# A change to a kernel

A Trainium2 kernel in raw Bass. Each change is traced through the code before it is run; then its result is given, and at the end why.

## The inputs

From the reference program:

~~~python
D_MODEL = 1024
BATCH = 1
SEQ = 128
DEPTH = 2
DEC_BATCH = 1
DEC_SEQ = 256
PAST_LEN = 128
GRID_W = 64
EPS = 1e-6
ATT_HEADS = 8
ATT_KV_HEADS = 2
HEAD_DIM = 64
ATT_GROUP = ATT_HEADS // ATT_KV_HEADS
ATT_W = ATT_HEADS * HEAD_DIM
KV_W = ATT_KV_HEADS * HEAD_DIM
ATT_COLS = ATT_W + 2 * KV_W
WINDOW = 128
BLK = 128
ROPE_BASE = 10000.0
RW_HEADS = 4
RW_HD = 64
RW_W = RW_HEADS * RW_HD
RW_W_RANK = 32
RW_A_RANK = 32
RW_G_RANK = 64
RW_COLS = 3 * RW_W + RW_W_RANK + RW_A_RANK + RW_G_RANK
RW_DECAY_SCALE = 0.606531
RW_GN_EPS = 64e-5
SSD_HEADS = 4
SSD_HD = 64
SSD_W = SSD_HEADS * SSD_HD
SSD_GROUPS = 2
SSD_STATE = 64
SSD_CONV_K = 3
SSD_CONV_DIM = SSD_W + 2 * SSD_GROUPS * SSD_STATE
SSD_CHUNK = 128
SSD_COLS = SSD_W + SSD_CONV_DIM + SSD_HEADS
IN_COLS = ATT_COLS + RW_COLS + SSD_COLS
MIX_W = ATT_W + RW_W + SSD_W
N_EXPERTS = 16
N_GROUPS = 4
EXP_PER_GROUP = N_EXPERTS // N_GROUPS
TOP_K = 2
D_FF = 256
MOE_BLK = 128
kernel_name = 'hybrid_diffusion_prefix_trunk_step'
~~~

The reference program's inputs, by name, type and shape:

~~~text
x_prompt: float32 [1, 128, 1024]
x_sample: float32 [1, 256, 1024]
cache_k: float32 [1, 2, 128, 2, 64]
cache_v: float32 [1, 2, 128, 2, 64]
state_rwkv: float32 [1, 2, 2, 4, 64, 64]
state_ssd: float32 [1, 2, 2, 4, 64, 64]
c: float32 [1, 1024]
c_ctx: float32 [1024]
w_mod: float32 [2, 1024, 6144]
b_mod: float32 [2, 6144]
norm1_w: float32 [2, 1024]
norm2_w: float32 [2, 1024]
w_in: float32 [2, 1024, 2436]
w_out: float32 [2, 1024, 1024]
q_norm_w: float32 [2, 64]
k_norm_w: float32 [2, 64]
attn_sink: float32 [2, 8]
rw_mu: float32 [2, 2, 896]
rw_w0: float32 [2, 2, 256]
rw_w_up: float32 [2, 2, 32, 256]
rw_a0: float32 [2, 2, 256]
rw_a_up: float32 [2, 2, 32, 256]
rw_g_up: float32 [2, 64, 256]
rw_k_k: float32 [2, 256]
rw_k_a: float32 [2, 256]
rw_r_k: float32 [2, 4, 64]
rw_ln_w: float32 [2, 256]
rw_ln_b: float32 [2, 256]
ssd_conv_w: float32 [2, 3, 512]
ssd_conv_b: float32 [2, 512]
ssd_dt_bias: float32 [2, 2, 4]
ssd_a_log: float32 [2, 2, 4]
ssd_d: float32 [2, 4]
ssd_norm_w: float32 [2, 256]
router_w: float32 [1024, 16]
router_bias: float32 [16]
exp_gate: float32 [2, 16, 1024, 256]
exp_up: float32 [2, 16, 1024, 256]
exp_down: float32 [2, 16, 256, 1024]
~~~

## The kernel

This version passes the check below. Parts that the changes do not touch are left out, as marked.

~~~python
import concourse.bass as bass
from concourse import mybir
from contextlib import ExitStack
DEPTH = 2
P = 128
D = 1024
KT = D // P
TILES = 3
COL = [0, P + 1, 2 * P + 1]
W = 3 * P + 1
LAT = COL[1]
TILE_COLUMNS = [(0, LAT), (LAT, COL[2]), (COL[2], W)]
# ... lines 13 to 29 left out
STORED = EXPERTS - HELD
# ... lines 31 to 51 left out
        for place in MOD_PLACES:
# ... lines 53 to 59 left out
    for at in [(m, x) for m in range(DEPTH) for x in MOD_PLACES]:
# ... lines 61 to 73 left out
RW_BATCHES = [(0, 0), (0, 1), (1, 0), (2, 1), (2, 0), (1, 1)]
# ... lines 75 to 110 left out
        for n, step in enumerate(RW_STEPS):
# ... lines 112 to 117 left out
    for step in recurrence(5):
# ... lines 119 to 127 left out
def columns(names):
    at, out = 0, {}
# ... lines 130 to 158 left out
def psum_plan():
    plan = []
    def g(consumer, *key):
        plan.append((key, consumer))
    def fill(l, place):
        for step in modulation_steps(l, place):
            g("a" if step[0] == "mod" else "v", *step)
    for l in range(DEPTH):
# ... lines 167 to 197 left out
        for step, t in ATT_STEPS:
# ... lines 199 to 210 left out
        for step, b in RW_ORDER:
            if step == "products":
                for half in range(2):
                    g("v", "g4", l, b, half)
# ... lines 215 to 229 left out
            elif step[:5] == "cross":
                for m in (b, b + 1):
                    g("v", "cross", l, m, int(step[-1]))
# ... lines 233 to 235 left out
                g("v", "tt", l, b, 0)
                g("a", "tt", l, b + 1, 0)
            elif step == "merge1":
                g("v", "tt", l, b, 1)
                g("a", "tt", l, b + 1, 1)
# ... lines 241 to 252 stand in the diff
            elif step == "output":
                for d in range(2):
                    g("v", "y", l, b, d)
                if b:
                    g("v", "yS", l, b)
# ... lines 258 to 286 left out
        for half in range(2):
# ... lines 288 to 327 left out
        for step, b in HELD_STEPS:
# ... lines 329 to 340 left out
    for key, _ in plan:
# ... lines 342 to 363 left out
def homes_of(stream, plan):
    order_of = {key: n for n, (key, _) in enumerate(plan)}
    last, number = [None] * len(HOMES), [0] * len(HOMES)
    home, before, count, early = [], [], [], set()
    was_lent = False
    for n, (where, _) in enumerate(stream):
        kind = where[0]
        wide = kind == "expert" and where[2] < EXPERTS
        key = stream[n][1]
        at = order_of[key[:3] + (0,) if key[0] == "out" else key]
# ... lines 374 to 405 left out
        last[i] = n
    loads = []
    for n, (where, _) in enumerate(stream):
        if n not in early:
            loads.append(n)
        after = []
# ... lines 412 to 422 left out
    for l in range(DEPTH):
        first = [n for n in loads if stream[n][0][:2] == ("expert", l) and
                 (HOMES[home[n]][0] in ("sq", "hT", "ring") if before[n] is None else stream[before[n]][0][0] == "fixed")]
        at = sorted(loads.index(n) for n in first)
        assert at == list(range(at[0], at[0] + len(at)))
        loads[at[0]:at[0] + len(at)] = sorted(first, key=lambda n: (free_at(n), n))
        more = [n for n in loads if stream[n][0][:2] == ("expert", l) and stream[n][0][2] >= EXPERTS]
        loads = [n for n in loads if n not in more]
        at = loads.index(next(n for n in loads if stream[n][0] == ("expert", l, STORED, 0)))
# ... lines 432 to 434 left out
def program(nc, a):
# ... lines 436 to 440 left out
    with ctx:
# ... lines 442 to 445 left out
        def shaped(ap, *dims):
            names = [f"d{i}" for i in range(len(dims))]
            sizes = {k: v for k, v in zip(names[1:], dims[1:])}
            return ap.rearrange(f"p ({' '.join(names)}) -> p {' '.join(names)}", **sizes)
# ... lines 450 to 490 left out
        def carve(base, *dims):
            n = 1
            for x in dims:
                n *= x
            assert base[1] + n <= base[2], (base, dims)
            ap = base[0][:, base[1]:base[1] + n]
            base[1] += n
            return shaped(ap, *dims) if len(dims) > 1 else ap
# ... lines 499 to 505 left out
        S = [[carve(rw, 4, 64) for _ in range(2)] for _ in range(2)]
# ... lines 507 to 522 left out
        diag = [carve(lent, 8, P) for _ in range(2)]
        att_cols = carve(lent, 3 * 64)
        v_tm = y_rw.rearrange("p k n -> p (k n)")[:, 0:TILES * P].rearrange("p (t n) -> p t n", t=TILES)
        tail = [u_flat, 0, 13 * (W + 2)]
        probsT = carve(tail, 3, 8, P)
        tail[1] = tail[2] - 4 * W
        assert tail[1] >= 3 * 8 * P
        conv = carve(tail, 4, W)
        rw2 = [arena, reuse, AREN]
        tail = [u_flat, 0, 13 * (W + 2)]
        spare = [tmp, 0, 2 * W]
        g4 = [carve(rw2, 4, 4, 64) for _ in RW_BATCHES]
# ... lines 535 to 538 left out
        cs = carve(lent, W)
        lora_at = LAYER_COLS["lora"][0]
        dt_t = small[:, lora_at:lora_at + W]
        neg_a = small[:, lora_at + W:lora_at + W + 4]
        r_rhs = carve(spare, 4, 64)
# ... lines 544 to 551 stand in the diff
        ss = [ring, KEPT * ITEM, SLOTS * ITEM]
        le = carve(ss, 8, W)
        ce = carve(ss, 8, 2 * P)
        decay_in = carve(ss, 4, 4)
        chunk_decay = carve(ss, 2, 4)
# ... lines 557 to 575 left out
        hidT = [carve(mo, P) for _ in range(2)]
# ... lines 577 to 579 left out
        arena_homes = [carve(mo, ITEM) for _ in range(ARENA_HOMES)]
# ... lines 581 to 595 left out
        held = [carve(at_o, 512) for _ in range(HELD)]
# ... lines 597 to 606 left out
        def bc(ap, dim, n):
            ap = ap.unsqueeze(dim)
            shape = list(ap.shape)
            shape[dim] = n
            return ap.broadcast_to(shape)
# ... lines 612 to 617 left out
        for key, consumer in plan:
            count[consumer] += 1
            read_no[key] = count[consumer]
        psum_filled = sem("psum_filled")
# ... lines 622 to 624 left out
        def open_bank(pe, *key):
            n = index[key]
            assert n == opened[0], (key, plan[opened[0]])
            opened[0] += 1
            if n >= 8:
                old, consumer = plan[n - 8]
                pe.wait_ge(psum_read[consumer], read_no[old])
            return banks[n % 8]
# ... lines 633 to 636 left out
        def filled(eng, *key):
            eng.wait_ge(psum_filled, index[key] + 1)
            return banks[index[key] % 8]
        def read(*key):
            consumer = plan[index[key]][1]
            released[consumer] += 1
            assert read_no[key] == released[consumer], key
            return psum_read[consumer]
        def taken(eng, *key):
            eng.wait_ge(psum_read[plan[index[key]][1]], read_no[key])
# ... lines 647 to 722 left out
        more_xb_loaded = [[sem(f"xb_loaded_{l}_{b}") for b in range(EXPERTS, BLOCKS)] for l in range(DEPTH)]
        more_ready = [[sem(f"more_weights_ready_{l}_{i}") for i in range(2 * EXPERT_ITEMS)] for l in range(DEPTH)]
        share_ready = sem("share_ready")
        y_written = [sem(f"y_written{i}") for i in range(3)]
        more_y_written = [[sem(f"y_written_{l}_{b}") for b in range(EXPERTS, BLOCKS)] for l in range(DEPTH)]
# ... lines 728 to 751 left out
        def _(sp):
# ... lines 753 to 820 left out
        def _(pool):
            pool.wait_ge(norm_consts_loaded, 16)
            pool.wait_ge(consts_loaded, 16)
            pool.tensor_copy(counting[:, 0:P], C("before")).then_inc(counting_ready, 1)
# ... lines 825 to 827 left out
            pool.dma_start(x_slots.rearrange("(b p) c -> p b c", p=SLOT),
                           bc(o_flat[0:SLOT, 0:D], 1, BLOCKS)).then_inc(slots_cleared, 16)
            pool.dma_start(y_slots[STORED * SLOT:, :].rearrange("(b p) c -> p b c", p=SLOT),
                           bc(o_flat[0:SLOT, 0:D], 1, BLOCKS - STORED)).then_inc(slots_cleared, 16)
            for l in range(DEPTH):
# ... lines 833 to 835 left out
                for b in range(len(RW_BATCHES)):
                    pool.wait_ge(powers_ready, len(RW_BATCHES) * l + b - b % 2 + 2)
                    left = g4[b][:, :, 2, :]
                    pool.tensor_tensor(left, left, bc(C("ident64"), 1, 4), ALU.add).then_inc(cross_left_ready, 1)
# ... lines 840 to 894 left out
        HALVES = (slice(0, 64), slice(64, P))
        @block.tensor
        def _(pe):
# ... lines 898 to 908 left out
            def mm(out, lhsT, rhs, start=True, stop=True):
                return nc.tensor.matmul(out, lhsT, rhs, start=start, stop=stop, skip_group_check=True)
# ... lines 911 to 961 left out
            def in_projection(l):
                for c in range(U_TILES):
# ... lines 964 to 966 left out
                    if U_ORDER[c] == UDT:
                        at = (c % 2) * KT * P
# ... lines 969 to 1031 left out
            def attention(l):
                def att_scores(t):
                    c0 = COL[t]
                    if t == 0:
                        banks_ = [open_bank(pe, "sc", l, 0, g) for g in range(2)]
                        pe.wait_ge(rope_ready, l + 1)
                        for m in range(4):
                            for g, side in enumerate(HALVES):
                                last = mm(banks_[g][:, m * P:(m + 1) * P], qn[side, m, 0:P], qn[side, 4, 0:P])
# ... lines 1041 to 1044 left out
                    for m in range(4):
                        banks_ = [open_bank(pe, "sc", l, t, 2 * m + g) for g in range(2)]
                        for swapped in ("", "_swapped"):
                            for g, side in enumerate(HALVES):
                                mm(banks_[g][:, band:band + P], C("ident" + swapped, side),
                                   C(f"ssd{2 - t}" + swapped, side), not swapped, False)
                        for g, side in enumerate(HALVES):
                            mm(banks_[g][:, 0:2 * P], qn[side, m, c0:c0 + P], qn[side, 4, LAT:W], False, False)
                        for g, side in enumerate(HALVES):
                            mm(banks_[g][:, 2 * P:3 * P], qn[side, m, c0:c0 + P], Lp("kc", side), False, True)\
                                .then_inc(psum_filled, 1)
                def att_values(t):
# ... lines 1057 to 1069 left out
                    for b in range(key_tiles(t)):
                        for g, side in enumerate(HALVES):
                            taken(pe, "pT", l, t, 1, b)
                            if t == 0:
                                v = v_tm[:, 0, side]
                            elif b < 2:
                                v = v_tm[:, 1 + b, side]
                            else:
                                v = Lp("vc")[:, side]
                            last = mm(bank[side, :], v, probsT[:, b, 4 * g:4 * g + 4, :], b == 0, b == key_tiles(t) - 1)
                    last.then_inc(psum_filled, 1)
                for step, t in ATT_STEPS:
                    if step == "scores":
                        att_scores(t)
                        if t != 1:
                            fill(l, f"sc{t}")
                    else:
# ... lines 1087 to 1105 stand in the diff
                    fill(l, b)
                elif step == "attended":
                    attended_output(l, b)
                elif step in RW_STEPS or step in ("products", "bases"):
                    inverse_step(l, step, b)
# ... lines 1111 to 1124 left out
            def ssd_step(l, step, k):
# ... lines 1126 to 1133 left out
                elif step == "ssd_rows":
                    banks_ = [open_bank(pe, "cs", l, 4 * d + k) for d in range(2)]
                    for d, bank in enumerate(banks_):
                        rows_ = slice(32 * d, 32 * d + 32)
                        pick = C("ident", rows_)[:, 32 * d + k:32 * d + k + 1].broadcast_to([32, P])
                        mm(bank[:, 0:W], pick, cs[rows_, :]).then_inc(psum_filled, 1)
# ... lines 1140 to 1145 left out
                elif step == "ssd_scores":
                    for g, p in enumerate(HALVES):
# ... lines 1148 to 1159 left out
            def products(l, b):
                t, d = RW_BATCHES[b]
                banks_ = [open_bank(pe, "g4", l, b, half) for half in range(2)]
                for i in range(2):
                    for k in range(2):
                        for c, q in enumerate(HALVES):
                            c0 = COL[t] + CHUNK * c
                            for half, p in enumerate(HALVES):
                                at = (2 * i + k) * P
                                last = mm(banks_[half][q, at:at + P], kb[p, k, d, i, c0:c0 + CHUNK],
# ... lines 1170 to 1172 left out
            def powers(l, b):
                t, d = RW_BATCHES[b]
                banks_ = [open_bank(pe, "nd", l, b, half) for half in range(2)]
                for i in range(2):
                    for c, q in enumerate(HALVES):
                        c0 = COL[t] + CHUNK * c
                        for half, p in enumerate(HALVES):
# ... lines 1180 to 1183 left out
            def inverse_step(l, step, b):
                pair = (b, b + 1)
                pw, pwT = [power[m][:, 0, :, :] for m in range(2)], [power[m][:, 1, :, :] for m in range(2)]
# ... lines 1187 to 1190 left out
                elif step == "bases":
                    for m in pair:
                        powers(l, m)
                elif step[:5] == "power":
                    k = int(step[-1])
                    if k == 1:
                        pe.wait_ge(powers_ready, len(RW_BATCHES) * l + b + 2)
                    if k < 4:
                        banks_ = [open_bank(pe, "p", l, m, k) for m in pair[::-1]]
                        if k > 1:
                            taken(pe, "p", l, b, k - 1)
                        last = sixteen(banks_, 256, pw[::-1], pwT[::-1], (1, 0))
                        if k < 3:
                            last = sixteen(banks_, 0, pwT[::-1], pw[::-1], (1, 0))
                        for ins in last:
                            ins.then_inc(psum_filled, 1)
                    if k > 1:
                        banks_ = [open_bank(pe, "t", l, m, k) for m in pair]
                        if k == 2:
                            pe.wait_ge(matrices_ready, len(RW_BATCHES) * l + b + 2)
                        if k == 4:
                            for m in pair:
                                taken(pe, "p", l, m, 3)
                        else:
                            pe.wait_ge(powers_plus_one, len(RW_BATCHES) * l + b + k - 1)
                        if k > 2:
                            for m in pair:
                                taken(pe, "t", l, m, k - 1)
                        for ins in sixteen(banks_, 0, [pwT[0], pwT[1] if k == 4 else cross[1]], inv):
                            ins.then_inc(psum_filled, 1)
                elif step == "transpose":
                    banks_ = [open_bank(pe, "tT", l, m) for m in pair]
                    for m in pair:
                        taken(pe, "t", l, m, 4)
                    one = bc(C("ident64"), 1, 4)
                    for ins in sixteen(banks_, 0, inv, [one, one]):
                        ins.then_inc(psum_filled, 1)
                elif step[:5] == "cross":
                    k = int(step[-1])
                    banks_ = [open_bank(pe, "cross", l, m, k) for m in pair]
                    if k:
                        for m in pair:
# ... lines 1233 to 1239 stand in the diff
                    taken(pe, "cross", l, b + 1, 0)
                    taken(pe, "tT", l, b + 1)
# ... lines 1242 to 1255 stand in the diff
                    b = q
                    t, d = RW_BATCHES[b]
                    c0 = COL[t]
                    bank = open_bank(pe, "kbt", l, b)
                    for i in range(2):
                        for k in range(2):
                            at = (2 * i + k) * P
                            last = tr(bank[:, at:at + P], kb[:, k, d, i, c0:c0 + P])
                    last.then_inc(psum_filled, 1)
                    return
# ... lines 1266 to 1284 stand in the diff
                        pe.wait_ge(state_ready, l + 1)
                    else:
                        taken(pe, "st", l, q - 1, 1)
# ... lines 1288 to 1309 stand in the diff
                    for j in range(4):
                        for d, side in enumerate(sides):
# ... lines 1312 to 1318 stand in the diff
                            last = mm(banks_[d][p, i * 64:i * 64 + 64], kb_tm[slot_of(batches[d])][side, 2 * i + 1, p],
                                      x_sol[side, j, :], False, True)
                            if j == 3:
# ... lines 1322 to 1328 stand in the diff
                                i, p = j // 2, HALVES[j % 2]
                                lhsT = rv_tm[side, i, tiles[d], p] if left is None else left[side, j, :]
                                last = mm(banks_[d][p, i * 64:i * 64 + 64], lhsT, g4[batches[d]][side, j, k, :],
                                          k == 1 and i == 0, k == 3)
                                if k == 3 and j == 3:
                                    last.then_inc(psum_filled, 1)
                    if q:
                        bank = open_bank(pe, "yS", l, q)
                        for i in range(2):
                            for d in range(2):
                                for p in HALVES:
                                    at = (2 * d + i) * 64
                                    last = mm(bank[p, at:at + 64], old[p, 2 * d + i, :],
# ... lines 1342 to 1357 left out
            def ssd_output(l, t):
# ... lines 1359 to 1363 left out
                for d in range(2):
                    for g in range(2):
                        for hh, p in enumerate(HALVES):
# ... lines 1367 to 1372 left out
                for d in range(2):
                    src = shaped(Lp("sssd"), 4, 64) if t == 1 + d else h_mid
                    for g, hh in ((0, 0), (1, 1), (0, 1), (1, 0)):
                        q = HALVES[g]
# ... lines 1377 to 1380 left out
            def out_projection(l):
                items_ = {}
                def add_features(bank, n, half, features):
# ... lines 1384 to 1386 left out
                    for k in features:
                        at = off + (k - first) * P
# ... lines 1389 to 1424 left out
            def moe(l):
# ... lines 1426 to 1459 left out
                def gathered(pair):
                    for k in range(2):
                        bank = open_bank(pe, "xp", l, pair, k)
                        if k == 0:
                            pe.wait_ge(picks_ready, 2 * l + pair + 1)
# ... lines 1465 to 1607 left out
        def _(act):
            chain = [0]
            def link(ins):
                chain[0] += 1
                ins.then_inc(chain_a, 1)
                act.wait_ge(chain_a, chain[0])
            def f(out, in_, func, **kw):
                return nc.scalar.activation(out, in_, func, **kw)
# ... lines 1616 to 1627 left out
            def fill(l, place):
                for kind, ml, c in modulation_steps(l, place):
# ... lines 1630 to 1632 left out
                    f(mod_rows[c % 2][:, 0:P], bank[:, 0:P], ACT.Copy).then_inc(read("mod", ml, c), 1)
# ... lines 1634 to 1667 left out
            def in_projection(l):
                for c in range(U_TILES):
# ... lines 1670 to 1673 left out
                    if c % 2:
                        bank = filled(act, "u", l, c)
                        tile = U_ORDER[c]
                        f(u[:, tile, 1:W + 1], bank[:, 0:W], ACT.Copy).then_inc(read("u", l, c), 1)
# ... lines 1678 to 1689 left out
            def after_u(l, step):
                if step[:4] == "lora":
# ... lines 1692 to 1696 left out
                    if i < 2:
                        bank = filled(act, "gg", l, i)
                        f(gate_rw[:, i, :], bank[:, 0:W], ACT.Copy).then_inc(read("gg", l, i), 1)
# ... lines 1700 to 1705 left out
                elif step == "rw_values":
                    for i in range(2):
                        bank = filled(act, "rvt", l, i)
                        f(rv_tm[:, i, :, :], shaped(bank[:, 0:3 * P], 3, P), ACT.Copy).then_inc(read("rvt", l, i), 1)
# ... lines 1710 to 1718 left out
                elif step == "v_columns":
                    bank = filled(act, "vt", l)
                    f(v_tm, shaped(bank[:, 0:3 * P], 3, P), ACT.Copy).then_inc(read("vt", l), 1)
                elif step == "dt_sums":
                    bank = filled(act, "dts", l)
                    f(u[0:DT_ROWS, UDT, 1:W + 1], bank[0:DT_ROWS, 0:W], ACT.Copy).then_inc(read("dts", l), 1)
# ... lines 1725 to 1792 left out
            def rwkv_step(l, step, b):
# ... lines 1794 to 1797 left out
                def copy(out, *key):
                    bank = filled(act, *key)
                    n = out.shape[1] * out.shape[2]
                    f(out, shaped(bank[:, 0:n], out.shape[1], out.shape[2]), ACT.Copy).then_inc(read(*key), 1)
                if step == "ssd_columns":
                    bank = filled(act, "dtt", l)
                    f(dtc, bank[:, 0:6 * DT_ROWS].rearrange("p (t k r) -> p t k r", t=TILES, k=2), ACT.Copy)\
                        .then_inc(read("dtt", l), 1)
                elif step == "ssd_rows":
                    for k in (b, 4 + b):
                        bank = filled(act, "cs", l, k)
                        f(le[:, k, :], bank[:, 0:W], ACT.Copy).then_inc(read("cs", l, k), 1)
# ... lines 1810 to 1812 left out
                elif step == "ssd_tokens":
                    bank = filled(act, "xt", l, b)
                    f(x_tm[:, b, :], bank[:, 0:3 * P], ACT.Copy).then_inc(read("xt", l, b), 1)
# ... lines 1816 to 1819 left out
                elif step[:5] == "power":
                    k = int(step[-1])
                    if k == 3:
                        filled(act, "t", l, b, 3)
                        bank = filled(act, "p", l, b, 3)
                        f(power[0][:, 1, :, :], shaped(bank[:, 256:512], 4, 64), ACT.Copy)\
                            .then_inc(read("p", l, b, 3), 1)
                    elif k < 3:
                        if k == 1:
                            act.wait_ge(matrices_ready, len(RW_BATCHES) * l + b + 2)
                        for m in (1, 0):
                            if k == 2 and m == 0:
                                filled(act, "t", l, b, 2)
                            elif k == 2:
                                act.wait_ge(powers_plus_one, len(RW_BATCHES) * l + b + 1)
                            copy(power[m].rearrange("p k j n -> p (k j) n"), "p", l, b + m, k)
                    if k > 1:
                        copy(inv[1], "t", l, b + 1, k)
                elif step == "transpose":
                    for m in (b, b + 1):
# ... lines 1840 to 1846 stand in the diff
                    if b >= 4:
# ... lines 1848 to 1856 stand in the diff
                bank = filled(act, "lgT", l)
                f(shaped(rt[:, 1, 0:32], 2, 16), shaped(bank[:, 0:64], 2, 32)[:, :, 0:16],
                  ACT.Sigmoid).then_inc(read("lgT", l), 1)
                for t in range(TILES):
                    for k in range(2):
                        bank = filled(act, "hm", l, t, k)
                        f(h_tm[:, t, 512 * k:512 * k + 512], bank[:, :], ACT.Copy).then_inc(read("hm", l, t, k), 1)
# ... lines 1864 to 1870 left out
                def copy_tokens(b):
                    bank = filled(act, "xb", l, b)
                    f(turned_at(b), shaped(bank[:, :], KT, SLOT), ACT.Copy).then_inc(read("xb", l, b), 1)
                def gathered(pair):
                    for k in range(2):
                        bank = filled(act, "xp", l, pair, k)
                        f(xbT[:, 2 * pair:2 * pair + 2, 4 * k:4 * k + 4, :].rearrange("p b c s -> p c b s"),
                          shaped(bank[:, :], 4, 2, SLOT), ACT.Copy).then_inc(read("xp", l, pair, k), 1)
# ... lines 1879 to 1886 left out
                for b in range(STORED):
# ... lines 1888 to 1897 left out
                    if b == 5:
                        for t in range(TILES):
                            bank = filled(act, "oh", l, t)
                            f(share[:, t, :, :], shaped(bank[:, :], HELD, P), ACT.Copy).then_inc(read("oh", l, t), 1)
# ... lines 1902 to 1915 left out
                for step, b in HELD_STEPS:
# ... lines 1917 to 1922 left out
                    elif step == "hT" and b in TURNED_BY_ACT:
                        bank = filled(act, "hT", l, b)
                        f(hidT[b % 2], bank[:, 0:P], ACT.Copy).then_inc(read("hT", l, b), 1)
# ... lines 1926 to 1948 left out
        def _(dve):
            v = nc.vector
            chain = [0]
            def link(ins):
                chain[0] += 1
                ins.then_inc(chain_v, 1)
                dve.wait_ge(chain_v, chain[0])
            def tt(out, x, y, op):
                return v.tensor_tensor(out, x, y, op)
# ... lines 1958 to 2219 left out
            def inverse_step(l, step, b):
                pair = (b, b + 1)
                one = bc(C("ident64"), 1, 4)
                def four(bank, at=0):
                    return shaped(bank[:, at:at + 256], 4, 64)
                if step == "products":
                    mask = bc(bc(C(f"rw{RW_BATCHES[b][1]}"), 1, 2), 1, 2)
                    for half in range(2):
                        bank = filled(dve, "g4", l, b, half)
                        tt(g4[b].rearrange("p j (a k) n -> p j a (k n)", k=2)[:, half::2, :, :],
                           shaped(bank[:, :], 2, 2, P), mask, ALU.mult)\
                            .then_inc(read("g4", l, b, half), 1)
                elif step == "bases":
# ... lines 2233 to 2235 left out
                    for s, m in enumerate(pair):
                        for half in range(2):
                            bank = filled(dve, "nd", l, m, half)
                            tt(power[s][:, 0, half::2, :], shaped(bank[:, 0:P], 2, 64),
                               bc(C(f"nd{RW_BATCHES[m][1]}"), 1, 2), ALU.mult).then_inc(read("nd", l, m, half), 1)
                    taken(dve, "g4", l, b + 1, 1)
                    for s, m in enumerate(pair):
                        tt(power[s][:, 1, :, :], g4[m][:, :, 2, :], bc(C("inv")[:, 0:64], 1, 4), ALU.mult)\
                            .then_inc(powers_ready, 1)
                    if b:
                        filled(dve, "cross", l, b - 1, 1)
                    taken(dve, "nd", l, b + 1, 1)
                    tt(inv[0], power[0][:, 0, :, :], one, ALU.add).then_inc(matrices_ready, 1)
                    for i, q in enumerate(HALVES):
                        last = tt(inv[1][HALVES[1 - i]], power[1][q, 0, :, :], bc(C("ident64", q), 1, 4), ALU.add)
                    last.then_inc(matrices_ready, 1)
                elif step[:5] == "power" and step != "power1":
                    k = int(step[-1])
                    if k < 4:
# ... lines 2255 to 2257 left out
                        tt(cross[1], power[1][:, 1, :, :], one, ALU.add).then_inc(powers_plus_one, 1)
                    if k == 3:
                        bank = filled(dve, "p", l, b + 1, 3)
                        dve.wait_ge(powers_plus_one, len(RW_BATCHES) * l + b + 2)
                        tt(power[1][:, 1, :, :], four(bank, 256), one, ALU.add).then_inc(read("p", l, b + 1, 3), 1)
                    bank = filled(dve, "t", l, b, k)
                    if k == 2:
                        dve.wait_ge(matrices_ready, len(RW_BATCHES) * l + b + 1)
                    else:
                        taken(dve, "t", l, b, k - 1)
                    tt(inv[0], inv[0], four(bank), ALU.add).then_inc(read("t", l, b, k), 1)
                elif step[:5] == "cross":
                    k = int(step[-1])
# ... lines 2271 to 2282 stand in the diff
            def recurrence_step(l, step, q):
# ... lines 2284 to 2294 stand in the diff
                            taken(dve, "st", l, q - 1, 1)
                        else:
                            dve.wait_ge(state_ready, l + 1)
                        for d in range(2):
                            k = slice(2 * d, 2 * d + 2)
                            last = tt(S_kept[:, k, :], old[:, k, :], bc(decay_step[:, k, chunk_of(q, d)], 2, 64), ALU.mult)
# ... lines 2301 to 2409 left out
            def routing(l):
# ... lines 2411 to 2428 left out
                def duels(out, x):
                    low, high, even, odd = x[:, :, 0:2], x[:, :, 2:4], x[:, :, 0::2], x[:, :, 1::2]
# ... lines 2431 to 2458 left out
                def pick(pair):
                    for e in (2 * pair, 2 * pair + 1):
                        for t in range(TILES):
                            at = 16 * t + e
# ... lines 2463 to 2469 left out
                tt(g3(19), shaped(bank[:, 0:48], TILES, 16), bc(first, 1, TILES), ALU.add).then_inc(read("pos", l), 1)
# ... lines 2471 to 2499 left out
            def moe(l):
# ... lines 2501 to 2504 left out
                def turned(b):
                    bank = filled(dve, "hT", l, b)
                    v.tensor_copy(hidT[b % 2], bank[:, 0:P]).then_inc(read("hT", l, b), 1)
# ... lines 2508 to 2665 left out
    row, col = i[:, None], i[None, :]
    same = lambda n: (row // n == col // n).astype(np.float32)
# ... lines 2668 to 2812 left out
~~~

## The check

Each version is built for the chip and then run in the instruction-level simulator with its race detector on. The run must end, and the outputs must be finite and agree with the reference within bounds. A version can fail by a data race, a semaphore race, a deadlock, NaN or inf, wrong values, a read of memory that it has not written, or a refusal by the build. The simulator fills memory that was never written with NaN and refuses most reads of bytes that still belong to an earlier tile.

## Change 1, to the kernel above

~~~diff
--- before.py
+++ after.py
@@ -241,12 +241,14 @@
             elif step == "factors":
                 g("a", "kbt", l, b)
             elif step == "values":
-                g("a", "rv", l, b)
+                for odd in range(2):
+                    g("a", "rv", l, b, odd)
             elif step == "carry":
                 for half in range(2):
                     g("v", "rS", l, b, half)
             elif step == "solve":
-                g("a", "x", l, b)
+                for odd in range(2):
+                    g("av"[odd], "x", l, b, odd)
             elif step == "state":
                 for d in range(2):
                     g("v", "st", l, b, d)
@@ -544,8 +546,10 @@
         power = [carve(tail, 2, 4, 64) for _ in range(2)]
         x_sol = carve(tail, 4, 64)
         inv = [carve(tail, 4, 64) for _ in range(2)]
-        invT = [carve(tail, 4, 64) for _ in RW_BATCHES]
-        cross = [carve(spare, 4, 64) for _ in range(2)]
+        invT_all = carve(tail, len(RW_BATCHES), 4, 64)
+        invT = [invT_all[:, b, :, :] for b in range(len(RW_BATCHES))]
+        cross_all = carve(spare, 2, 4, 64)
+        cross = [cross_all[:, m, :, :] for m in range(2)]
         r_values = [carve(tail, 4, 64) for _ in range(CHUNKS)]
         ar = shaped(hT_flat, 2, 2, 2, W)
         kb = shaped(sq_flat, 2, 2, 2, W)
@@ -1087,19 +1091,23 @@
                         att_values(t)
                         if t:
                             fill(l, f"pv{t}")
-            def sixteen(banks_, at, lhsT, rhs, turned=(0, 1)):
+            def sixteen(banks_, at, lhsT, rhs, turned=(0, 1), place=lambda m, j: j):
                 for j in range(4):
                     last = []
                     for m in range(2):
                         for i, q in enumerate(HALVES):
                             out = HALVES[(i + turned[m]) % 2]
-                            ins = mm(banks_[m][out, at + 64 * j:at + 64 * j + 64], lhsT[m][q, j, :], rhs[m][q, j, :])
+                            ins = mm(banks_[m][out, at + 64 * j:at + 64 * j + 64], lhsT[m][q, place(m, j), :], rhs[m][q, j, :])
                         last.append(ins)
                 return last
-            def eight(bank, at, lhsT, rhs):
+            def sixteen_by(turned, banks_, lhsT, rhs):
+                last = [None, None]
                 for j in range(4):
-                    for q in HALVES:
-                        last = mm(bank[q, at + 64 * j:at + 64 * j + 64], lhsT[q, j, :], rhs[q, j, :])
+                    for m in sorted(range(2), key=lambda m: turned(m, j)):
+                        for i, q in enumerate(HALVES):
+                            k = turned(m, j)
+                            at = 64 * (2 * m + j // 2)
+                            last[k] = mm(banks_[k][HALVES[(i + k) % 2], at:at + 64], lhsT[m][q, j, :], rhs[m][q, j, :])
                 return last
             def rwkv_step(l, step, b):
                 if step == "fill":
@@ -1233,7 +1241,8 @@
                             taken(pe, "t", l, m, 5)
                     else:
                         pe.wait_ge(cross_left_ready, len(RW_BATCHES) * l + b + 2)
-                    for ins in sixteen(banks_, 0, [g4[m][:, :, 2, :] for m in pair], inv):
+                    left = [g4[m][:, :, 2, :] for m in pair]
+                    for ins in sixteen_by(lambda m, j: (m + j) % 2, banks_, left, inv) if k else sixteen(banks_, 0, left, inv):
                         ins.then_inc(psum_filled, 1)
                 elif step == "merge0":
                     banks_ = [open_bank(pe, "t", l, m, 5) for m in pair]
@@ -1242,14 +1251,14 @@
                     for ins in sixteen(banks_, 0, [invT[m] for m in pair], cross):
                         ins.then_inc(psum_filled, 1)
                     banks_ = [open_bank(pe, "tt", l, m, 0) for m in pair]
-                    for m in range(2):
-                        eight(banks_[m], 0, cross[m], invT[pair[m]]).then_inc(psum_filled, 1)
+                    for ins in sixteen_by(lambda m, j: j % 2, banks_, cross, [invT[m] for m in pair]):
+                        ins.then_inc(psum_filled, 1)
                 elif step == "merge1":
                     banks_ = [open_bank(pe, "tt", l, m, 1) for m in pair]
                     taken(pe, "cross", l, b + 1, 1)
                     for m in pair:
                         taken(pe, "tt", l, m, 0)
-                    for ins in sixteen(banks_, 0, cross, [invT[m] for m in pair]):
+                    for ins in sixteen(banks_, 0, cross, [invT[m] for m in pair], place=lambda m, j: j ^ m):
                         ins.then_inc(psum_filled, 1)
             def recurrence_step(l, step, q):
                 if step == "factors":
@@ -1266,19 +1275,22 @@
                 chain, old = int(q >= CONTEXT_STEPS), S[int(q >= CONTEXT_STEPS)][q % 2]
                 chunks = [chunk_of(q, d) for d in range(2)]
                 sides = [HALVES[c % 2] for c in chunks]
+                turned = lambda d, j: HALVES[(chunks[d] + j) % 2]
                 starts = [COL[c // 2] + CHUNK * (c % 2) for c in chunks]
                 tiles = [c // 2 for c in chunks]
                 batches = [batch_of(q, d) for d in range(2)]
                 if step == "values":
-                    bank = open_bank(pe, "rv", l, q)
+                    banks_ = [open_bank(pe, "rv", l, q, odd) for odd in range(2)]
                     for d in range(2):
                         taken(pe, "g4", l, batches[d], 1)
                     for j in range(4):
                         for d, side in enumerate(sides):
                             p = HALVES[j % 2]
-                            last = mm(bank[side, 64 * j:64 * j + 64], g4[batches[d]][side, j, 0, :],
+                            at = 64 * (j // 2)
+                            last = mm(banks_[j % 2][turned(d, j), at:at + 64], g4[batches[d]][side, j, 0, :],
                                       rv_tm[side, j // 2, tiles[d], p])
-                    last.then_inc(psum_filled, 1)
+                            if j >= 2 and d:
+                                last.then_inc(psum_filled, 1)
                 elif step == "carry":
                     banks_ = [open_bank(pe, "rS", l, q, half) for half in range(2)]
                     if q == CONTEXT_STEPS:
@@ -1288,22 +1300,24 @@
                     for i in range(2):
                         for d, side in enumerate(sides):
                             for half, p in enumerate(HALVES):
-                                last = mm(banks_[half][side, i * 64:i * 64 + 64],
+                                last = mm(banks_[half][turned(d, half), i * 64:i * 64 + 64],
                                           ar[p, d, i, 0, starts[d]:starts[d] + CHUNK], old[p, 2 * d + i, :])
                                 if i and d:
                                     last.then_inc(psum_filled, 1)
                 elif step == "solve":
-                    bank = open_bank(pe, "x", l, q)
+                    banks_ = [open_bank(pe, "x", l, q, odd) for odd in range(2)]
                     for d in range(2):
                         taken(pe, "tt", l, batches[d], 1)
-                    taken(pe, "rv", l, q)
+                    taken(pe, "rv", l, q, 1)
                     if q:
                         taken(pe, "rS", l, q, 1)
                     rhs = r_rhs if q else r_values[0]
                     for j in range(4):
                         for d, side in enumerate(sides):
-                            last = mm(bank[side, 64 * j:64 * j + 64], invT[batches[d]][side, j, :], rhs[side, j, :])
-                    last.then_inc(psum_filled, 1)
+                            rows_, at = turned(d, j), 64 * (j // 2)
+                            last = mm(banks_[j % 2][side, at:at + 64], invT[batches[d]][rows_, j, :], rhs[rows_, j, :])
+                            if j >= 2 and d:
+                                last.then_inc(psum_filled, 1)
                 elif step == "state":
                     banks_ = [open_bank(pe, "st", l, q, d) for d in range(2)]
                     taken(pe, "kbt", l, batches[1])
@@ -1312,7 +1326,8 @@
                             i, p = j // 2, HALVES[j % 2]
                             mm(banks_[d][p, i * 64:i * 64 + 64], kb_tm[slot_of(batches[d])][side, 2 * i, p],
                                rv_tm[side, i, tiles[d], p], i == 0, False)
-                    taken(pe, "x", l, q)
+                    for odd in range(2):
+                        taken(pe, "x", l, q, odd)
                     for j in range(4):
                         for d, side in enumerate(sides):
                             i, p = j // 2, HALVES[j % 2]
@@ -1322,7 +1337,8 @@
                                 last.then_inc(psum_filled, 1)
                 elif step == "output":
                     banks_ = [open_bank(pe, "y", l, q, d) for d in range(2)]
-                    taken(pe, "x", l, q)
+                    for odd in range(2):
+                        taken(pe, "x", l, q, odd)
                     for k, left in ((1, None), (3, x_sol)):
                         for j in range(4):
                             for d, side in enumerate(sides):
@@ -1840,7 +1856,8 @@
                         copy(invT[m], "tT", l, m)
                 elif step == "merge0":
                     copy(inv[1], "t", l, b + 1, 5)
-                    copy(invT[b + 1], "tt", l, b + 1, 0)
+                    bank = filled(act, "tt", l, b + 1, 0)
+                    f(invT_all[:, b:b + 2, 1::2, :], shaped(bank[:, 0:256], 2, 2, 64), ACT.Copy).then_inc(read("tt", l, b + 1, 0), 1)
                 elif step == "merge1":
                     copy(invT[b + 1], "tt", l, b + 1, 1)
                 elif step == "factors":
@@ -1848,9 +1865,10 @@
                         filled(act, "st", l, b - 3, 1)
                     copy(kb_tm[slot_of(b)], "kbt", l, b)
                 elif step == "values":
-                    copy(r_values[b], "rv", l, b)
+                    for odd in range(2):
+                        copy(r_values[b][:, odd::2, :], "rv", l, b, odd)
                 elif step == "solve":
-                    copy(x_sol, "x", l, b)
+                    copy(x_sol[:, 0::2, :], "x", l, b, 0)
             def moe(l):
                 bank = filled(act, "lg", l, 1)
                 f(rt[:, 1, 32:48], bank[:, 0:EXPERTS], ACT.Sigmoid).then_inc(read("lg", l, 1), 1)
@@ -2271,12 +2289,16 @@
                     mask = C("inv")[:, 64 * (1 + k):64 * (2 + k)]
                     for m in range(2):
                         bank = filled(dve, "cross", l, b + m, k)
-                        tt(cross[m], four(bank), bc(mask, 1, 4), ALU.mult).then_inc(read("cross", l, b + m, k), 1)
+                        if k:
+                            tt(cross_all[:, :, m::2, :], shaped(bank[:, 0:256], 2, 2, 64), bc(bc(mask, 1, 2), 1, 2), ALU.mult)\
+                                .then_inc(read("cross", l, b + m, k), 1)
+                        else:
+                            tt(cross[m], four(bank), bc(mask, 1, 4), ALU.mult).then_inc(read("cross", l, b + m, k), 1)
                 elif step == "merge0":
                     bank = filled(dve, "t", l, b, 5)
                     v.tensor_copy(inv[0], four(bank)).then_inc(read("t", l, b, 5), 1)
                     bank = filled(dve, "tt", l, b, 0)
-                    v.tensor_copy(invT[b], four(bank)).then_inc(read("tt", l, b, 0), 1)
+                    v.tensor_copy(invT_all[:, b:b + 2, 0::2, :], shaped(bank[:, 0:256], 2, 2, 64)).then_inc(read("tt", l, b, 0), 1)
                 elif step == "merge1":
                     bank = filled(dve, "tt", l, b, 1)
                     v.tensor_copy(invT[b], four(bank)).then_inc(read("tt", l, b, 1), 1)
@@ -2284,11 +2306,14 @@
                 chain, final = int(q >= CONTEXT_STEPS), q == CONTEXT_STEPS - 1
                 old, new = S[chain][q % 2], S[chain][1 - q % 2]
                 if step == "carry":
-                    taken(dve, "rv", l, q)
+                    taken(dve, "rv", l, q, 1)
                     for half in range(2):
                         bank = filled(dve, "rS", l, q, half)
                         tt(r_rhs[:, half::2, :], shaped(bank[:, 0:P], 2, 64), r_values[q][:, half::2, :], ALU.add)\
                             .then_inc(read("rS", l, q, half), 1)
+                elif step == "solve":
+                    bank = filled(dve, "x", l, q, 1)
+                    v.tensor_copy(x_sol[:, 1::2, :], shaped(bank[:, 0:P], 2, 64)).then_inc(read("x", l, q, 1), 1)
                 elif step == "state":
                     if q:
                         if q > CONTEXT_STEPS or q == 1:
~~~

### Trace

1. The hunks, in order.
 - `psum_plan`: "rv" and "x" become two banks per step. "rv" both go to ACT ("a"). "x" 0 goes to "a" and "x" 1 to "v".
 - Carving: `invT_all` (6,4,64) and `cross_all` (2,4,64) replace lists of the same total size.
 - `sixteen` gets `place` on its lhsT index; `eight` becomes `sixteen_by`.
 - PE cross1, merge0 "tt" 0 and merge1 change bank and row placement.
 - PE values, carry and solve use `turned`. State and output wait for both "x" keys.
 - ACT: merge0 writes odd heads of two batches, values makes two copies, solve copies even heads.
 - DVE: cross1 and merge0 write strided slots of both batches, carry waits on "rv" 1, and a "solve" branch is new.

2. Space and shapes. `invT_all` takes 6*4*64 = 1536 elements, as six carves of 256 did, and `cross_all` takes 512. Both sit at the same place in the carve order, so offsets do not move. `invT[b]` is still [128,4,64].

3. Rows before the change, for m=1. `inv[1]` starts swapped in `bases` (`inv[1][HALVES[1 - i]]`). The "t" products at k=2, 3, 4 with turned (0,1) make it unswapped, swapped, unswapped. "tT" then leaves `invT[b+1]` swapped. Cross 0 reads unswapped `g4` and `inv[1]` and leaves `cross[1]` swapped. "t" 5 multiplies swapped by swapped and gives unswapped. These parts are unchanged.

4. merge0 "tt" 0: `sixteen_by(lambda m, j: j % 2, banks_, cross, ...)`. Head j goes to bank j%2, column 64*(2m + j//2), and bank 1 flips halves.
 - Bank 0 holds m=0 heads 0,2 and m=1 heads 0,2. DVE writes them to `invT_all[:, b:b+2, 0::2, :]`, the right slots.
 - Bank 1 holds heads 1,3 of each. ACT writes `1::2`.
 - Rows: m=0 even plain, odd swapped; m=1 even still swapped, odd flipped to plain. So `invT[m]` head j is swapped exactly when m+j is odd.

5. Cross 1 uses bank (m+j)%2.
 - Bank 0 gets m=0 heads 0,2 and m=1 heads 1,3. DVE writes `cross_all[:, :, 0::2, :]`, so `cross[1]` slots 0,2 hold heads 1,3.
 - Bank 1 gets m=0 heads 1,3 and m=1 heads 0,2, written to slots 1,3.
 - So slot s of `cross[1]` holds head s^1. A head is swapped exactly when m+j is odd, as in step 4.
 - The mask is the same for every head, and it served both row orders of `cross[m]` before.

6. Does merge1 pair head with head? `place=lambda m, j: j ^ m` is applied as `lhsT[m][q, place(m, j), :], rhs[m][q, j, :]`, so only the lhsT is permuted. For m=1, j=0: `cross[1]` slot 1 is head 0, swapped; `invT[1]` slot 0 is head 0, swapped. For j=3: slot 2 is head 3, plain, against `invT[1]` head 3, plain. They match. With turned (0,1), m=1 is flipped, giving swapped for odd heads; m=0 is not flipped and is swapped for odd heads too. Both batches end in one layout: odd heads swapped.

7. The consumers of that layout. Values writes head j at `turned(d, j)`, bank j%2, column 64*(j//2); ACT copies to `r_values[b][:, odd::2, :]`, so odd heads are swapped. Carry writes bank `half` at `turned(d, half)`, so head 2i+half agrees with `r_values` in the add. Solve reads `invT` and `rhs` at `rows_ = turned(d, j)`, and writes at `side`. `x_sol` is therefore plain, which state and output read at `[side, j, :]`. At q=0 the rhs is `r_values[0]`, in the same layout.

8. Row tiles in one bank. The Trainium skill's PSUM page warns that two TensorE writes from different row tiles of one tiling mode into one bank and quadrant collide unless ordered. In `sixteen_by`, bank k sends row tile i to half (i+k)%2 always. In values and solve, bank 0 keeps halves and bank 1 flips them. In carry, bank `half` is fed by one row tile only. No half of a bank sees two row tiles. Each product is complete in one matmul with start and stop, so clearing bits of neighbouring columns loses no sum.

9. Fill increments. `filled` needs `psum_filled` to rise in plan order, after the bank is complete.
 - Cross 1, j=3: order is m=1 (bank 0), then m=0 (bank 1). `last[0]` precedes `last[1]`, and only bank 1 is written afterwards.
 - "tt" 0: `last[0]` is j=2, m=1; j=3 writes only bank 1.
 - Values and solve: `if j >= 2 and d` picks j=2 (bank 0) and j=3 (bank 1).
 MATMULs complete in program order, as the Trainium skill's tensor-engine page states, so each count means a whole bank.

10. Could DVE overwrite `invT` even heads of b+1 while PE still reads them? The "t" 5 reads precede "tt". After `last[0]` the only remaining "tt" reads are j=3, an odd slot. ACT writes odd slots after bank 1. The strides are disjoint. merge1 then waits `taken(pe, "tt", l, m, 0)` for both m, one on each engine, covering all four quarter-writes. The merge1 evacuations overwrite both sets only after its fill.

11. `cross` reuse: DVE writes `cross_all` only after cross 1 fills, which follows the merge0 reads on PE. merge1 waits `taken(pe, "cross", l, b + 1, 1)`, DVE's second read. `bases` waits for `filled(dve, "cross", l, b - 1, 1)`, which is still the final cross 1 matmul, so `inv` is free.

12. `x_sol` has two writers, in disjoint heads. State and output take both odd=0 (ACT) and odd=1 (DVE). An old `x_sol` still being read by PE is protected because each write waits for a later fill. `r_values` is covered by `taken(pe, "rv", l, q, 1)` and DVE's matching wait; ACT's count for odd 1 includes odd 0.

13. Operands. DVE's 4-D `tensor_tensor` has one PSUM input and three free dims, as `products` does. The ACT output [128,2,2,64] matches the bank's 256 columns. `copy` takes 2*64 columns from a strided head slice.

14. Does the longer rotation make a cycle? `open_bank` waits on entry n-8; state opens "st" before taking "x", but "x" is already filled by then. DVE's new solve wait is for that earlier fill. The DVE dispatcher that reaches `recurrence_step` with "solve" and the body of `RW_ORDER` are left out, so its order there is not visible; nor is any other use of `eight` or the old keys.

15. Forecast: the riskiest access is the permuted `cross[1]` against unpermuted `invT[1]` in merge1. It is closed by `place` acting on lhsT only. The remaining doubt lies in hidden dispatch. A pass is expected.

Verdict before the run: it passes the check (chance of passing: 88 in 100).

### Result

The version passed the check. It also gave the right result on a Trainium2 chip.

## Why change 1 passed

A near version failed with a data race:

~~~text
PsumBankConflict: PSUM bank conflict (core 0): PE WRITE(bank7) and the earlier PE WRITE(bank7) both use PSUM bank 7, partitions 64-95, and nothing orders them: the earlier instruction is PE instruction #905 and engine PE is only synchronized with PE instructions through #880. PSUM collision: two Tensor Engine matmuls from different row tiles (stationary operands at SBUF partitions 64 and 0, tiling mode 64x64) write the same PSUM bank quadrant (partitions 64-127 and 64-127) without ordering. The PE array runs different row tiles of one tiling mode concurrently; on trn2 this is NRT error 1004 (PSUM_COLLISION) at 4 or more fp32 columns per matmul and silently wrong sums at 1-2 columns.
[cut]
~~~

From that version to this one (the hunks that bear on the fault; 9 others are left out):

~~~diff
--- before.py
+++ after.py
@@ -1088,17 +1092,21 @@
                         if t:
                             fill(l, f"pv{t}")
-            def sixteen(banks_, at, lhsT, rhs, turned=lambda m, j: m):
+            def sixteen(banks_, at, lhsT, rhs, turned=(0, 1), place=lambda m, j: j):
                 for j in range(4):
                     last = []
                     for m in range(2):
                         for i, q in enumerate(HALVES):
-                            out = HALVES[(i + turned(m, j)) % 2]
-                            ins = mm(banks_[m][out, at + 64 * j:at + 64 * j + 64], lhsT[m][q, j, :], rhs[m][q, j, :])
+                            out = HALVES[(i + turned[m]) % 2]
+                            ins = mm(banks_[m][out, at + 64 * j:at + 64 * j + 64], lhsT[m][q, place(m, j), :], rhs[m][q, j, :])
                         last.append(ins)
                 return last
-            def eight(bank, at, lhsT, rhs):
+            def sixteen_by(turned, banks_, lhsT, rhs):
+                last = [None, None]
                 for j in range(4):
-                    for i, q in enumerate(HALVES):
-                        last = mm(bank[HALVES[(i + j) % 2], at + 64 * j:at + 64 * j + 64], lhsT[q, j, :], rhs[q, j, :])
+                    for m in sorted(range(2), key=lambda m: turned(m, j)):
+                        for i, q in enumerate(HALVES):
+                            k = turned(m, j)
+                            at = 64 * (2 * m + j // 2)
+                            last[k] = mm(banks_[k][HALVES[(i + k) % 2], at:at + 64], lhsT[m][q, j, :], rhs[m][q, j, :])
                 return last
             def rwkv_step(l, step, b):
@@ -1234,5 +1242,6 @@
                     else:
                         pe.wait_ge(cross_left_ready, len(RW_BATCHES) * l + b + 2)
-                    for ins in sixteen(banks_, 0, [g4[m][:, :, 2, :] for m in pair], inv, lambda m, j: (m + k * j) % 2):
+                    left = [g4[m][:, :, 2, :] for m in pair]
+                    for ins in sixteen_by(lambda m, j: (m + j) % 2, banks_, left, inv) if k else sixteen(banks_, 0, left, inv):
                         ins.then_inc(psum_filled, 1)
                 elif step == "merge0":
@@ -1243,6 +1252,6 @@
                         ins.then_inc(psum_filled, 1)
                     banks_ = [open_bank(pe, "tt", l, m, 0) for m in pair]
-                    for m in range(2):
-                        eight(banks_[m], 0, cross[m], invT[pair[m]]).then_inc(psum_filled, 1)
+                    for ins in sixteen_by(lambda m, j: j % 2, banks_, cross, [invT[m] for m in pair]):
+                        ins.then_inc(psum_filled, 1)
                 elif step == "merge1":
                     banks_ = [open_bank(pe, "tt", l, m, 1) for m in pair]
@@ -1250,5 +1259,5 @@
                     for m in pair:
                         taken(pe, "tt", l, m, 0)
-                    for ins in sixteen(banks_, 0, cross, [invT[m] for m in pair]):
+                    for ins in sixteen(banks_, 0, cross, [invT[m] for m in pair], place=lambda m, j: j ^ m):
                         ins.then_inc(psum_filled, 1)
             def recurrence_step(l, step, q):
@@ -1278,7 +1287,9 @@
                         for d, side in enumerate(sides):
                             p = HALVES[j % 2]
-                            last = mm(bank[turned(d, j), 64 * j:64 * j + 64], g4[batches[d]][side, j, 0, :],
+                            at = 64 * (j // 2)
+                            last = mm(banks_[j % 2][turned(d, j), at:at + 64], g4[batches[d]][side, j, 0, :],
                                       rv_tm[side, j // 2, tiles[d], p])
-                    last.then_inc(psum_filled, 1)
+                            if j >= 2 and d:
+                                last.then_inc(psum_filled, 1)
                 elif step == "carry":
                     banks_ = [open_bank(pe, "rS", l, q, half) for half in range(2)]
@@ -1304,7 +1315,8 @@
                     for j in range(4):
                         for d, side in enumerate(sides):
-                            rows_ = turned(d, j)
-                            last = mm(bank[side, 64 * j:64 * j + 64], invT[batches[d]][rows_, j, :], rhs[rows_, j, :])
-                    last.then_inc(psum_filled, 1)
+                            rows_, at = turned(d, j), 64 * (j // 2)
+                            last = mm(banks_[j % 2][side, at:at + 64], invT[batches[d]][rows_, j, :], rhs[rows_, j, :])
+                            if j >= 2 and d:
+                                last.then_inc(psum_filled, 1)
                 elif step == "state":
                     banks_ = [open_bank(pe, "st", l, q, d) for d in range(2)]
@@ -1843,5 +1857,6 @@
                 elif step == "merge0":
                     copy(inv[1], "t", l, b + 1, 5)
-                    copy(invT[b + 1], "tt", l, b + 1, 0)
+                    bank = filled(act, "tt", l, b + 1, 0)
+                    f(invT_all[:, b:b + 2, 1::2, :], shaped(bank[:, 0:256], 2, 2, 64), ACT.Copy).then_inc(read("tt", l, b + 1, 0), 1)
                 elif step == "merge1":
                     copy(invT[b + 1], "tt", l, b + 1, 1)
@@ -2274,10 +2290,14 @@
                     for m in range(2):
                         bank = filled(dve, "cross", l, b + m, k)
-                        tt(cross[m], four(bank), bc(mask, 1, 4), ALU.mult).then_inc(read("cross", l, b + m, k), 1)
+                        if k:
+                            tt(cross_all[:, :, m::2, :], shaped(bank[:, 0:256], 2, 2, 64), bc(bc(mask, 1, 2), 1, 2), ALU.mult)\
+                                .then_inc(read("cross", l, b + m, k), 1)
+                        else:
+                            tt(cross[m], four(bank), bc(mask, 1, 4), ALU.mult).then_inc(read("cross", l, b + m, k), 1)
                 elif step == "merge0":
                     bank = filled(dve, "t", l, b, 5)
                     v.tensor_copy(inv[0], four(bank)).then_inc(read("t", l, b, 5), 1)
                     bank = filled(dve, "tt", l, b, 0)
-                    v.tensor_copy(invT[b], four(bank)).then_inc(read("tt", l, b, 0), 1)
+                    v.tensor_copy(invT_all[:, b:b + 2, 0::2, :], shaped(bank[:, 0:256], 2, 2, 64)).then_inc(read("tt", l, b, 0), 1)
                 elif step == "merge1":
                     bank = filled(dve, "tt", l, b, 1)
~~~

The place most likely to break is one PSUM bank receiving both row tiles in the same quadrant. The Trainium skill's PSUM page states the rule: two TensorE writes from different row tiles of one tiling mode into one bank and quadrant collide unless ordered.

The near version's message reports this in bank 7: stationary operands at partitions 64 and 0, both writing partitions 64-127. Its `out = HALVES[(i + turned(m, j)) % 2]`, called with `(m + k * j) % 2`, flips halves per head while staying in `banks_[m]`. At k=1, m=0, head 0 sends row tile 64 to the upper half; head 1 sends row tile 0 there. Its `eight`, values and solve mixed row tiles too. The message does not name the step, and the printed lines do not settle it; merge0's `eight` is issued before cross 1, since cross 1 takes the "t" 5 that merge0 fills.

Here the flip also chooses the bank: `banks_[k][HALVES[(i + k) % 2], at:at + 64]`. Bank 0 always keeps halves and bank 1 always flips them. Values and solve use `banks_[j % 2]` the same way.

The mixed head order this causes is undone by `cross_all[:, :, m::2, :]`, `invT_all[:, b:b + 2, 1::2, :]` and `place=lambda m, j: j ^ m`, so merge1 multiplies matching heads on matching rows. Afterwards both batches hold odd heads swapped, as solve's `rows_` expects.

The trace in hindsight. Step 8 decided it: it names the row-tile rule and shows that each half of a bank is fed by one row tile in `sixteen_by`, values, solve and carry. Steps 4 to 7 close the value risk by following rows and slots through merge1 to `x_sol`. One phrase in step 1 is false: merge1 does not change its bank or row placement, only the lhsT slot it reads through `place`, as step 6 says.

Step 14 left the DVE dispatch of "solve" and its order open because those lines are not printed; the pass settles that it is reached and orders correctly. Step 12's claim that each `x_sol` write waits for a later fill rests partly on the left-out step order.

To carry over. When a matmul rewrite flips output halves per head, check that every half of each PSUM bank still receives only one row tile of a given tiling mode, unless a wait or an explicit drain orders the writes; if the flip moves heads between banks, follow each head's slot and rows to the next multiply.
